# Transformer layers with sparse attention, gated mixing and mixture of experts

A Trainium2 kernel in raw Bass, and a series of changes to it. Each change is traced through the code, then its result is given.

The program is recorded first: each of five `Queue` objects (`pe`, `act`, `dve`, `pool`, `sp`) collects waits and instructions, and `emit_all` then writes each list onto its engine. A token is a counter, a value and a loop, and cross-engine order is kept by waits on such tokens. `sp` streams weights into the slots of `RING`, the tensor engine multiplies into eight PSUM banks, the vector and scalar engines empty them, mostly into regions of `AR`, and `pool` computes the reciprocal roots of `pow_rstd` by `ALU.pow`. The experts run in `Fori` loops, where a loop token waits for `it * step` plus an offset and a `Lag` token refers to the previous pass. An "after" op waits for the total that a loop with a run-time count has reached.

## The inputs

The reference program's inputs, by name, type and shape:

~~~text
x: float32 [1, 512, 1024]
rel_bias: float32 [32, 8]
norm_mix_pre: float32 [1, 1024]
norm_mix_post: float32 [1, 1024]
norm_ffn_pre: float32 [1, 1024]
norm_ffn_post: float32 [1, 1024]
w_in: float32 [1, 1024, 2328]
cmp_pos_k: float32 [1, 32, 64]
cmp_w1_k: float32 [1, 2048, 256]
cmp_w2_k: float32 [1, 256, 64]
cmp_pos_v: float32 [1, 32, 64]
cmp_w1_v: float32 [1, 2048, 256]
cmp_w2_v: float32 [1, 256, 64]
gmlp_ln_g: float32 [1, 512]
gmlp_ln_b: float32 [1, 512]
gmlp_w_s: float32 [1, 8, 128, 128]
gmlp_b_s: float32 [1, 8, 128]
w_out: float32 [1, 1024, 1024]
w_gate_up: float32 [1, 1024, 5632]
w_down: float32 [1, 2816, 1024]
p_2: float32 [1, 1, 512, 256]
positions_2: int32 [1, 512]
attn_norm_2: float32 [1, 1024]
w_in_2: float32 [1, 1024, 2048]
q_norm_2: float32 [1, 64]
k_norm_2: float32 [1, 64]
lam_q1_2: float32 [1, 64]
lam_k1_2: float32 [1, 64]
lam_q2_2: float32 [1, 64]
lam_k2_2: float32 [1, 64]
subln_2: float32 [1, 128]
w_pool_2: float32 [1, 4, 128, 128]
pool_scale_2: float32 [1, 512]
w_out_2: float32 [1, 1024, 1024]
ffn_norm_2: float32 [1, 1024]
w_router_2: float32 [1, 1024, 32]
b_router_2: float32 [1, 32]
w_gate_2: float32 [1, 32, 1024, 1024]
b_gate_2: float32 [1, 32, 1024]
w_up_2: float32 [1, 32, 1024, 1024]
b_up_2: float32 [1, 32, 1024]
w_down_2: float32 [1, 32, 1024, 1024]
b_down_2: float32 [1, 32, 1024]
ple_gate_norm_2: float32 [1, 1024]
w_ple_gate_2: float32 [1, 1024, 1024]
w_ple_proj_2: float32 [1, 256, 1024]
ple_post_norm_2: float32 [1, 1024]
~~~

## The kernel

This version passes the check below. Parts that the changes do not touch are left out, as marked.

~~~python
import math
from contextlib import ExitStack
import numpy as np
import concourse.bass as bass
from concourse import mybir
F32 = mybir.dt.float32
BF16 = mybir.dt.bfloat16
I32 = mybir.dt.int32
U32 = mybir.dt.uint32
ALU = mybir.AluOpType
ACT = mybir.ActivationFunctionType
AX = mybir.AxisListType
NEG = -1e30
EPS = 1e-6
FF = 2816
NE = 32
NOV = 16
NBLK = NE + NOV
FREQ = (500000.0 ** (-np.arange(0, 16, 2, dtype=np.float32) / 16)).astype(np.float32)
class Ctr:
    def __init__(self, sem):
        self.sem, self.n = sem, 0
    def up(self, k, loop=None):
        self.n += k
        return (self, self.n, loop)
class Loop:
    def __init__(self, count):
        self.count, self.marks, self.step = count, {}, {}
class Lag:
    def __init__(self, loop, name):
        self.loop, self.name = loop, name
class Queue:
    def __init__(self, name, sem):
        self.name, self.ctr, self.ops, self.seen, self.loop = name, Ctr(sem), [], {}, None
    def wait(self, *tokens):
        for t in tokens:
            if t is None:
                continue
            if isinstance(t, (list, tuple)) and not (len(t) == 3 and isinstance(t[0], Ctr)):
                self.wait(*t)
                continue
            if self.loop is None and not isinstance(t, Lag):
                if self.seen.get(t[0], 0) >= t[1]:
                    continue
                self.seen[t[0]] = t[1]
            self.ops.append(("wait", t))
    def do(self, f, *tokens, chain=True, inc=True):
        self.wait(*tokens)
        if chain and self.ctr.n:
            self.wait((self.ctr, self.ctr.n, self.loop))
        if not inc:
            self.ops.append(("do", f, None, 0))
            return None
        self.ops.append(("do", f, self.ctr.sem, 1))
        return self.ctr.up(1, self.loop)
    def dma(self, f, ctr, *tokens):
        self.wait(*tokens)
        self.ops.append(("do", f, ctr.sem, 16))
        return ctr.up(16, self.loop)
    def last(self):
        return (self.ctr, self.ctr.n, self.loop)
def bc(v, n):
    return v.unsqueeze(len(v.shape)).broadcast_to(list(v.shape) + [n])
def mid(v, n):
    return v.unsqueeze(1).broadcast_to([v.shape[0], n] + list(v.shape[1:]))
def program(nc, A, dbg=None):
    ctx = ExitStack()
    with ctx:
        def sb(name, shape, dt=F32):
            return ctx.enter_context(nc.sbuf_tensor(name, shape, dt))
        def sem(name):
            return ctx.enter_context(nc.semaphore(name))
        SLOT = 2048
        NS = 12
        RING = sb("RING", [128, NS, SLOT])
        X = sb("X", [128, 4, 1024])
        CST = sb("CST", [128, 384])
        IDT, TRIU = CST[:, 0:128], CST[:, 128:256]
        GT = sb("GT", [128, 88])
        SMALL = sb("SMALL", [128, 320])
        NAR = nc.sbuf_bytes_remaining // 4 - 320
        AR = sb("AR", [128, NAR])
        SELB = sb("SELB", [128, 128 + NBLK + 16], BF16)
        IDX = sb("IDX", [128, 64 + 16 + 16 + 8], I32)
        MX8 = sb("MX8", [128, 4, 8])
        MI8 = sb("MI8", [128, 4, 8], U32)
        PS = [ctx.enter_context(nc.psum_tensor(f"PS{i}", [128, 512], F32)) for i in range(8)]
        xs_d = nc.dram_tensor("xs_scr", [512, 1024], F32).ap()
        y_d = nc.dram_tensor("y_scr", [NBLK * 128, 1024], F32).ap()
        slot_d = nc.dram_tensor("slot_scr", [128 * 64, 1], I32).ap()
        pe, act, dve, pool, sp = (Queue(n, sem("q_" + n)) for n in ("pe", "act", "dve", "pool", "sp"))
        queues = [pe, act, dve, pool, sp]
        pool.settle, sp.settle = sem("settle_pool"), sem("settle_sp")
        pe.settle = act.settle = dve.settle = None
        counters = [q.ctr for q in queues]
        def dsem(name):
            c = Ctr(sem("d_" + name))
            counters.append(c)
            return c
        def barrier(*extra):
            toks = [q.last() for q in queues if q.ctr.n]
            for q in queues:
                q.wait(*toks, *extra)
        def probe(name, view, tok):
            if dbg is not None and name in dbg:
                c = dsem("dbg_" + name)
                sp.dma(lambda e, it: e.dma_start(dbg[name], view), c, tok)
                sp.wait((c, c.n, None))
        slot_sem = [dsem(f"w{i}") for i in range(NS)]
        slot_free = [None] * NS
        ring_pos = [0]
        ring_n = [NS - 2]
        def load(*parts):
            s = ring_pos[0] % ring_n[0]
            ring_pos[0] += 1
            sp.wait(slot_free[s])
            tok = None
            flat = RING[:, s, :]
            for dst, src in parts:
                tok = sp.dma(lambda e, it, d=dst(flat), r=src: e.dma_start(d, r), slot_sem[s])
            return s, flat, tok
        def chunk(src, k0, nk, c0, nc_):
            d = lambda f: f[:, 0:nk * nc_].rearrange("p (k n) -> p k n", k=nk)
            r = src[k0 * 128:(k0 + nk) * 128, c0:c0 + nc_].rearrange("(k p) n -> p k n", p=128)
            s, flat, tok = load((d, r))
            return s, d(flat), tok
        def mm(out, a, b, start=True, stop=True, toks=(), inc=False):
            pe.wait(*toks)
            return pe.do(lambda e, it: e.matmul(out, a, b, start=start, stop=stop), chain=False, inc=inc)
        def tr(out, a, ident, inc=False):
            return pe.do(lambda e, it: e.transpose(out, a, ident), chain=False, inc=inc)
        free = [None] * 8
        def ar(off, n, p0=0, p1=128):
            assert off + n <= NAR, (off + n, NAR)
            return AR[p0:p1, off:off + n]
        def cols(off, a, n):
            return ar(off, a * n).rearrange("p (a n) -> p a n", a=a)
        d_c = dsem("c")
        d_x = [dsem(f"x{i}") for i in range(4)]
        t_x = [sp.dma(lambda e, it, i=i: e.dma_start(X[:, i, :], A["x"][0, i * 128:(i + 1) * 128, :]), d_x[i])
               for i in range(4)]
        act.dma(lambda e, it: e.dma_start(CST[:, 0:384], A["c_cst"]), d_c)
        GR = ar(0, 128, 0, 84)
        gains = ["norm_mix_pre", "norm_ffn_pre", "attn_norm_2", "ffn_norm_2", "ple_gate_norm_2"]
        for n, g in enumerate(gains):
            act.dma(lambda e, it, n=n, g=g: e.dma_start(
                AR[n * 8:n * 8 + 8, 0:128], A[g].rearrange("o (a b) -> (o a) b", b=128)), d_c)
        act.dma(lambda e, it: e.dma_start(AR[40:44, 0:128], A["pool_scale_2"].rearrange("o (a b) -> (o a) b", b=128)), d_c)
        for r0, nm in ((44, "cmp_pos_k"), (60, "cmp_pos_v")):
            act.dma(lambda e, it, r0=r0, nm=nm: e.dma_start(
                AR[r0:r0 + 16, 0:128], A[nm].rearrange("o (a b) d -> (o a) (b d)", b=2)), d_c)
        act.dma(lambda e, it: e.dma_start(AR[76:84, 0:128], A["gmlp_b_s"].rearrange("o g t -> (o g) t")), d_c)
        OH = RING[:, NS - 1, 0:576].bitcast(BF16)
        for part in range(3):
            act.dma(lambda e, it, part=part: e.dma_start(
                AR[32 * part:32 * part + 32, 128:136], A["rel_bias"]), d_c)
        t_c = act.dma(lambda e, it: e.dma_start(OH[0:97, 0:1152], A["c_oh"].bitcast(BF16)), d_c)
        mh = pool.do(lambda e, it: e.memset(SMALL[:, 0:8], -0.5))
        R4, SS4, M4 = SMALL[:, 8:12], SMALL[:, 12:16], SMALL[:, 16:20]
        NEGH = SMALL[:, 0:4]
        pe.wait(t_c)
        t = tr(PS[7][:, 0:84], GR, IDT[0:84, 0:84], inc=True)
        t_g = dve.do(lambda e, it: e.tensor_copy(GT[:, 0:84], PS[7][:, 0:84]), t)
        free[7] = t_g
        def pow_rstd(width, ssv, outv, mv, scale, eps, t_ss):
            t1 = dve.do(lambda e, it: e.tensor_scalar(mv, ssv, scale, eps, ALU.mult, ALU.add), t_ss)
            return pool.do(lambda e, it: e.tensor_tensor(outv, mv, SMALL[:, 0:1].broadcast_to([128, width]) if width != 4 else NEGH, ALU.pow), t1, mh)
        DG = SMALL[:, 0:0]
        def rms_T(JUNK, DIAG, XT, gcol, t_in, busy, banks=(0, 1)):
# ... lines 170 to 177 left out
            for j in range(8):
                b = banks[j % len(banks)]
                pe.wait(t_d, free[b])
                for i in range(4):
                    t = mm(PS[b][:, i * 128:(i + 1) * 128], X[:, i, j * 128:(j + 1) * 128], DIAG[:, i, :],
                           inc=(i == 3))
                if j % 2 == 0:
                    free[b] = act.do(lambda e, it, j=j, b=b: e.activation(XT[:, j, :], PS[b][:, :], ACT.Copy, scale=GT[:, gcol + j:gcol + j + 1]),
                                     t, t_g, busy, chain=False)
                else:
                    free[b] = dve.do(lambda e, it, j=j, b=b: e.tensor_scalar(XT[:, j, :], PS[b][:, :], GT[:, gcol + j:gcol + j + 1], None, ALU.mult),
                                     t, t_g, busy, chain=False)
                out.append(free[b])
            return out
        def ws_tile(bank, parts, m0, mw, XT, t_xt):
            pe.wait(free[bank])
            n, total = 0, sum(v.shape[1] for _, v, _ in parts)
            for s, v, tok in parts:
                pe.wait(tok)
                for k in range(v.shape[1]):
                    t = mm(PS[bank][0:mw, :], v[:, k, m0:m0 + mw], XT[:, n, :], n == 0, n == total - 1,
                           toks=(t_xt[n],), inc=(n == total - 1))
                    n += 1
            return t
        def tm_tile(out, bank, parts, c0, cw, XT, i, t_xt):
            pe.wait(free[bank])
            n, total = 0, sum(v.shape[1] for _, v, _ in parts)
            for s, v, tok in parts:
                pe.wait(tok)
                for k in range(v.shape[1]):
                    t = mm(out, XT[:, n, i * 128:(i + 1) * 128], v[:, k, c0:c0 + cw], n == 0, n == total - 1,
                           toks=(t_xt[n],), inc=(n == total - 1))
                    n += 1
            return t
        def release(parts, tok):
            for s, _, _ in parts:
                slot_free[s] = tok
        o = 256
        XT = cols(o, 8, 512); o_xt = o; o += 4096
        QT = cols(o, 4, 512); o_qt = o; o += 2048
        KT4 = cols(o, 4, 512); o += 2048
        U = cols(o, 4, 512); o_u = o; o += 2048
        V = cols(o, 4, 512); o_v = o; o += 2048
        VS = cols(o, 4, 128); o += 512
        VWG = cols(o, 4, 152); o += 608
        BC = ar(o, 1024).rearrange("p (i h c) -> p i h c", i=4, h=8); o_bc = o; o += 1024
        WK = ar(o, 3072); o_wk = o; o += 3072
        KC = ar(o, 64); o += 64
        VC = ar(o, 512).rearrange("p (g h d) -> p g h d", g=2, h=4); o += 512
        DIAG = cols(o, 4, 128); o += 512
        ATS = ar(o, 256); o += 256
        ROWS = ar(o, 1024); o += 1024
        BF = RING[:, NS - 2:NS, :].rearrange("p a n -> p (a n)").rearrange("p (h k) -> p h k", h=8)
        TB = AR[0:96, 128:136]
# ... lines 232 to 266 left out
        WIN = A["w_in"][0]
        parts = [chunk(WIN, 0, 4, 512, 512), chunk(WIN, 4, 4, 512, 512)]
        KCT = [WK[:, 0:512], WK[:, 512:1024]]
        KK = [cols(o_u, 2, 512), cols(o_u + 1024, 2, 512)]
        BLK = [ar(o_v + 1024 * n, 1024).rearrange("p (k g c) -> p k g c", k=16, g=2) for n in range(2)]
# ... lines 272 to 285 left out
                    def f(e, it, n=n, par=par, r=r):
                        src = KK[n][64 * par:64 * par + 64, :, :].rearrange("p g (c k s) -> p s k g c", k=8, s=2)[:, par, :, :, r:r + 31]
                        pos = GT[64 * par:64 * par + 64, 44 + 16 * n + 8 * r:52 + 16 * n + 8 * r]
                        pos = pos.unsqueeze(2).unsqueeze(3).broadcast_to([64, 8, 2, 31])
                        return e.tensor_tensor(BLK[n][64 * par:64 * par + 64, 8 * r:8 * r + 8, :, 0:31], src, pos, ALU.add)
# ... lines 291 to 321 left out
        HID = [ar(o_wk + 1024 + 128 * n, 128).rearrange("p (m g c) -> p m g c", m=2, g=2) for n in range(2)]
        t_w2 = []
        W2 = [ar(o_wk + 1280, 256).rearrange("p (m d) -> p m d", m=2), ar(o_wk + 1536, 128).rearrange("p (m d) -> p m d", m=2)]
        HIDR = ar(o_wk + 1664, 512).rearrange("p (x r c) -> p x r c", x=4, r=4)
# ... lines 326 to 330 left out
        for n, nm in enumerate(("cmp_w1_k", "cmp_w1_v")):
# ... lines 332 to 334 left out
            for m in range(2):
                for k in range(16):
                    s, v, tok = cks[k // 8]
                    pe.wait(tok)
                    t = mm(PS[b][:, m * 64:m * 64 + 62].rearrange("p (g c) -> p g c", g=2),
                           v[:, k % 8, m * 128:(m + 1) * 128], BLK[n][:, k, :, 0:31], k == 0, k == 15, inc=(k == 15))
# ... lines 341 to 351 left out
            else:
# ... lines 353 to 358 left out
                for g in range(2):
                    for h in range(4):
                        tv = dve.do(lambda e, it, g=g, h=h: e.tensor_copy(
                            VC[32 * h:32 * h + 32, g, h, :], PS[2][32 * h:32 * h + 32, 64 * g:64 * g + 64]), t, chain=(g == 0 and h == 0))
                free[2] = t_vc = tv
        t_cmp_pe = pe.last()
        d_r = dsem("rows")
        LNG = ROWS[:, 0:512]
        LNB = ROWS[:, 512:1024]
        act.dma(lambda e, it: e.dma_start(LNG, A["gmlp_ln_g"].broadcast_to([128, 512])), d_r)
        t_rows = act.dma(lambda e, it: e.dma_start(LNB, A["gmlp_ln_b"].broadcast_to([128, 512])), d_r)
        LNS, LNM, LNV = ATS[:, 0:4], ATS[:, 4:8], ATS[:, 8:12]
        for half in range(2):
            c0 = 1304 + 512 * half
            parts = [chunk(WIN, 0, 4, c0, 512), chunk(WIN, 4, 4, c0, 512)]
            for i in range(4):
                b = 4 + i if half == 0 else i
                t = tm_tile(PS[b][:, :], b, parts, 0, 512, XT, i, t_xt)
                if half == 0:
                    free[b] = t_u = act.do(lambda e, it, i=i, b=b: e.activation(U[:, i, :], PS[b][:, :], ACT.Gelu_apprx_tanh), t, t_cmp_pe)
                else:
                    free[b] = t_v = act.do(lambda e, it, i=i, b=b: e.activation(V[:, i, :], PS[b][:, :], ACT.Gelu_apprx_tanh, accum_out=LNS[:, i:i + 1]), t, t_cmp_pe)
            release(parts, t)
        t_win_pe = t
        t = dve.do(lambda e, it: e.tensor_scalar(LNM, LNS, 1.0 / 512, None, ALU.mult), t_v)
        for i in range(4):
# ... lines 385 to 392 left out
        MIX = cols(o_xt, 4, 1024)
        WS8 = ar(o_wk + 1024, 1024).rearrange("p (g s) -> p g s", g=8)
        WST = ar(o_wk + 2048, 1024).rearrange("p (g s) -> p g s", g=8)
        d_ws = dsem("ws")
        t_ws = act.dma(lambda e, it: e.dma_start(WS8, A["gmlp_w_s"][0].rearrange("g t s -> t g s")), d_ws, t_cmp_pe)
        for hb in range(2):
            b = 6 + hb
            pe.wait(free[b], t_ws)
            for g in range(4):
                t = tr(PS[b][:, g * 128:(g + 1) * 128], WS8[:, 4 * hb + g, :], IDT, inc=(g == 3))
            free[b] = t_wst = dve.do(lambda e, it, hb=hb, b=b: e.tensor_tensor(
                WST[:, 4 * hb:4 * hb + 4, :], PS[b][:, :].rearrange("p (g s) -> p g s", g=4), mid(TRIU, 4), ALU.mult), t)
        for g in range(8):
            b = 4 + g // 2
            if g % 2 == 0:
                pe.wait(free[b], t_wst, t_zv)
            t = mm(PS[b][:, (g % 2) * 256:(g % 2) * 256 + 256].rearrange("p (n d) -> p n d", n=4), WST[:, g, :],
                   V[:, :, g * 64:(g + 1) * 64], inc=True)
            for gg in (g - 1, g) if g % 2 else ():
                free[b] = t_gm = dve.do(lambda e, it, g=gg, b=b: e.scalar_tensor_tensor(
                    MIX[:, :, 512 + g * 64:576 + g * 64], PS[b][:, (g % 2) * 256:(g % 2) * 256 + 256].rearrange("p (n d) -> p n d", n=4),
                    GT[:, 76 + g:77 + g], U[:, :, g * 64:(g + 1) * 64], ALU.add, ALU.mult), t, t_win_pe, chain=False)
        probe("V", ar(o_v, 2048), t_gm)
        probe("QT", ar(o_qt, 2048), t_gm)
        probe("KC", KC, t_gm)
        probe("VC", VC, t_gm)
        probe("BF", BF, t_gm)
        probe("BC", BC, t_gm)
        LG = [WK[:, 512 * n:512 * n + 512] for n in range(2)]
        PX = [WK[:, 1024 + 512 * n:1536 + 512 * n] for n in range(2)]
        PT = [WK[:, 2048 + 512 * n:2560 + 512 * n] for n in range(2)]
        GATE = VWG[:, :, 128:152].rearrange("p i (h b) -> p i h b", b=3)
        WST_done = pe.last()
        pt_busy = [WST_done, WST_done]
        px_busy = [None, None]
        for i in range(4):
# ... lines 429 to 435 left out
            for par in range(2):
                b = (0, 6)[par] + z
                pe.wait(free[b], t_kc, t_q)
                for h in range(par, 8, 2):
                    g = h // 4
                    t = mm(PS[b][:, (h // 2) * 32:(h // 2) * 32 + 32], QT[64 * par:64 * par + 64, h // 2, i * 128:(i + 1) * 128],
                           KC[64 * par:64 * par + 64, g * 32:g * 32 + 32], inc=(h >= 6))
                free[b] = dve.do(lambda e, it, lg=lg, b=b, i=i, par=par: e.tensor_tensor(
                    lg[:, par::2, :], PS[b][:, 0:128].rearrange("p (h c) -> p h c", h=4), BC[:, i, par::2, :], ALU.add), t, t_gm)
            dve.do(lambda e, it, lg=lg: e.tensor_reduce(mx, lg, AX.X, ALU.max))
            dve.do(lambda e, it: e.tensor_scalar(mx, mx, -1e29, None, ALU.max))
# ... lines 447 to 458 left out
            for hb in range(2):
                t = mm(PS[4 + z][:, hb * 256:(hb + 1) * 256], PT[z][:, hb * 128:(hb + 1) * 128],
                       VC[:, hb, :, :], inc=(hb == 1))
            pt_busy[z] = t
            free[4 + z] = t_o = dve.do(lambda e, it, i=i, z=z: e.tensor_tensor(
                MIX[:, i, 0:512].rearrange("p (h d) -> p h d", h=8),
                PS[4 + z][:, :].rearrange("p (h d) -> p h d", h=8), bc(cf, 64), ALU.mult), t, tcf)
        probe("OC", MIX, t_o)
        def attention(units, banks, LG, PX, PT, NM, RS, lg_busy, px_busy, pt_busy, t_start):
            S, T, O = banks
            st = {}
            N = len(units)
# ... lines 471 to 511 left out
        RS = ATS[:, 80:144]
        RI = ATS[:, 144:208]
# ... lines 514 to 520 left out
                    def fin(m, ps, t, te, i=i, h=h, br=br):
                        dve.do(lambda e, it: e.reciprocal(RI[:, m:m + 1], RS[:, m:m + 1]), te, chain=False)
                        dve.do(lambda e, it: e.tensor_tensor(RI[:, m:m + 1], RI[:, m:m + 1], GATE[:, i, h, 1 + br:2 + br], ALU.mult), t_sg)
                        dst = MIX[:, i, h * 64:(h + 1) * 64]
                        return dve.do(lambda e, it: e.scalar_tensor_tensor(dst, ps[:, 0:64], RI[:, m:m + 1], dst, ALU.mult, ALU.add), t)
# ... lines 526 to 543 left out
        def proj_all(parts_of, XTv, t_xt_, nk, banks_of):
            res = []
            for half in range(2):
                banks = banks_of[half]
                n = 0
                for (k0, kn) in parts_of:
                    part = yield (half, k0, kn)
                    s, v, tok = part
                    pe.wait(tok)
                    for k in range(kn):
                        for i in range(4):
# ... lines 555 to 562 left out
        def run_proj(W, kparts, XTv, t_xt_, nk, banks_of):
            g = proj_all(kparts, XTv, t_xt_, nk, banks_of)
            try:
                ask = next(g)
                while True:
                    half, k0, kn = ask
                    ask = g.send(chunk(W, k0, kn, 512 * half, 512))
            except StopIteration as e:
                return e.value
        def post_norm_add(res, banks_of, GROW, JUNK, t_row):
            SSP = SMALL[:, 20:28]
# ... lines 574 to 591 left out
        MIXT = cols(o_u, 8, 512)
        t_mt = mixT(MIXT, MIX, 8, [t_mix, t_gm])
        act.wait(dve.last(), t_gm)
        t_row = act.dma(lambda e, it: e.dma_start(ROWS, A["norm_mix_post"].broadcast_to([128, 1024])), d_r, t_zv)
        K8 = [(0, 4), (4, 4)]
# ... lines 597 to 600 left out
        HIDT = cols(4096, 22, 512)
# ... lines 602 to 610 left out
        WGU = A["w_gate_up"][0]
# ... lines 612 to 642 left out
        Z = cols(o, 4, 2048); o_z = o; o += 8192
        QT2 = cols(o, 4, 512); o += 2048
        KT2 = cols(o, 4, 512); o += 2048
        WB = ar(o, 3072); o += 3072
        DIAG3 = cols(o, 4, 128); o += 512
        AT2 = ar(o, 512); o += 512
        SUB = ar(o, 128); o += 128
        QKN = ar(o, 128); o += 128
        MF = RING[:, NS - 2, 0:512]
        BAND = RING[:, NS - 1, 0:1536].rearrange("p (g a n) -> p g a n", g=4, a=3)
        LAMV = RING[:, NS - 2, 512:768]
        WPL = RING[:, NS - 2, 1024:1536].rearrange("p (g d) -> p g d", g=4)
        POSI = IDX[:, 96:100]
# ... lines 656 to 682 left out
        MIXU = XT3
        PLT = [WB[:, 0:512], WB[:, 512:1024]]
# ... lines 685 to 702 left out
        LM = AT2[:, 0:8]
# ... lines 704 to 714 left out
        PF = AT2[:, 8:12]
        ANG = AT2[:, 128:160].rearrange("p (i f) -> p i f", i=4)
        KR = AT2[:, 160:192].rearrange("p (i f) -> p i f", i=4)
        COS = AT2[:, 192:224].rearrange("p (i f) -> p i f", i=4)
        SIN = AT2[:, 224:256].rearrange("p (i f) -> p i f", i=4)
        FRQ = CST[:, 256:264]
        MAGIC = 12582912.0
# ... lines 722 to 736 left out
        SQ = AT2[:, 256:320].rearrange("p (i a) -> p i a", i=4)
        SR = AT2[:, 320:384].rearrange("p (i a) -> p i a", i=4)
        JK = WB[:, 1024:2048]
# ... lines 740 to 745 left out
        ROT = WB[:, 2048:2560].rearrange("p (n a f) -> p n a f", n=4, a=16)
# ... lines 747 to 769 left out
        MX = Z[:, :, 0:512]
# ... lines 771 to 775 left out
        SO = AT2[:, 16:32]
# ... lines 777 to 783 left out
                    def fin(m, ps, t, te, i=i, h=h, c=c):
                        dve.do(lambda e, it: e.reciprocal(RI2[:, m:m + 1], RS2[:, m:m + 1]), te, t_tr, chain=False)
                        dst = MX[:, i, h * 128:(h + 1) * 128]
                        if c == 0:
                            return dve.do(lambda e, it: e.tensor_scalar(dst, ps[:, 0:128], RI2[:, m:m + 1], None, ALU.mult), t)
                        dve.do(lambda e, it: e.tensor_scalar(RI2[:, m:m + 1], RI2[:, m:m + 1], LM[:, 5:6], None, ALU.mult), t_lam)
                        tt = dve.do(lambda e, it: e.scalar_tensor_tensor(dst, ps[:, 0:128], RI2[:, m:m + 1], dst, ALU.mult, ALU.add), t)
                        dve.do(lambda e, it: e.tensor_tensor_reduce(out=DIAG3[:, 0, :], in0=dst, in1=dst, scale=1.0, scalar=0.0,
                                                                   op0=ALU.mult, op1=ALU.add, accum_out=SO[:, 4 * i + h:4 * i + h + 1]))
                        return tt
# ... lines 794 to 816 left out
        EMB = cols(o, 4, 1024); o_emb = o; o += 4096
        XG = ar(o, 1024); o += 1024
        XGT = cols(o, 8, 128); o += 1024
        T1 = ar(o, 512); o += 512
        T2 = ar(o, 512); o += 512
        HH = ar(o, 1024); o += 1024
        HT = cols(o, 8, 128); o += 1024
        YY = ar(o, 1024); o += 1024
        B3 = ar(o, 1536).bitcast(BF16); o += 1536
        RT = ar(o, 2048); o_rt = o; o += 2048
        DIAG4 = cols(o, 4, 128); o += 512
        WR = RT[:, 0:256].rearrange("p (k e) -> p k e", k=8)
        BR = RT[:, 256:288]
        LGT = RT[:, 288:416].rearrange("p (i e) -> p i e", i=4)
        OHK = RT[:, 416:928].rearrange("p (i k e) -> p i k e", i=4, k=4)
        MSK = RT[:, 928:992].bitcast(BF16).rearrange("p (i e) -> p i e", i=4)
        ONB = RT[:, 992:1120].bitcast(BF16)
        POSE = RT[:, 1120:1248].rearrange("p (i e) -> p i e", i=4)
        QE = RT[:, 1248:1376].rearrange("p (i e) -> p i e", i=4)
        BLE = RT[:, 1376:1504].rearrange("p (i e) -> p i e", i=4)
        TMPE = RT[:, 1504:1632].rearrange("p (i e) -> p i e", i=4)
        OVB = RT[:, 1632:1664]
        OVC = RT[:, 1664:1668]
        BLKK = RT[:, 1668:1684].rearrange("p (i k) -> p i k", i=4)
        POSK = RT[:, 1684:1700].rearrange("p (i k) -> p i k", i=4)
        SIX = RT[:, 1700:1716].rearrange("p (i k) -> p i k", i=4)
        DST = RT[:, 1716:1732].rearrange("p (i k) -> p i k", i=4)
        GK = RT[:, 1732:1748].rearrange("p (i k) -> p i k", i=4)
        GS = RT[:, 1748:1752]
        CMPB = RT[0:32, 1752:1768]
        EOV = RT[0:1, 1768:1800]
        IOTE = CST[:, 264:296]
        TRI32 = CST[0:32, 296:328]
        IOT16 = CST[:, 328:344]
        IOTB = CST[:, 344:345]
        TRI32I = CST[0:32, 345:377]
        SIXI = IDX[:, 64:80].rearrange("p (i k) -> p i k", i=4)
        DSTI = IDX[:, 80:96].rearrange("p (i k) -> p i k", i=4)
        TOK = IDX[:, 100:104]
        EOVI = SMALL[0:1, 64:96].bitcast(I32)
        GKEEP = SMALL[:, 96:112].rearrange("p (i k) -> p i k", i=4)
        DSTK = SMALL[:, 112:128].bitcast(U32)
        LIST = SMALL[:, 128:192].bitcast(I32)
        SELN = SELB[:, 128:128 + NBLK]
        LCOL = SMALL[:, 192:193].bitcast(I32)
        d_rt = dsem("rt")
        act.dma(lambda e, it: e.dma_start(WR, A["w_router_2"][0].rearrange("(k p) e -> p k e", p=128)), d_rt)
        act.dma(lambda e, it: e.dma_start(BR, A["b_router_2"].broadcast_to([128, 32])), d_rt)
        act.dma(lambda e, it: e.dma_start(ONB, A["c_onb"].bitcast(BF16)), d_rt)
        t_rt = act.dma(lambda e, it: e.dma_start(TOK, A["c_tok"]), d_rt)
        d_bi = dsem("bias")
        BRAW = [HH, YY, XG]
        BR2 = cols(o_emb, 3, 1024)
        for w, nm in enumerate(("b_gate_2", "b_up_2", "b_down_2")):
            for part in range(3):
                t_bi = act.dma(lambda e, it, w=w, nm=nm, part=part: e.dma_start(
                    BRAW[w][32 * part:32 * part + 32, :], A[nm][0]), d_bi)
        d_zero = dsem("zero")
        d_y = dsem("y")
        tz = pool.do(lambda e, it: e.memset(EMB[:, 3, :], 0.0))
        tzi = pool.do(lambda e, it: e.memset(IDX[:, 0:64], 0))
        t_zs = act.dma(lambda e, it: e.dma_start(slot_d.rearrange("(p b) o -> p (b o)", b=64), IDX[:, 0:64]), d_zero, tzi)
        for b in range(NOV):
            t_zy = act.dma(lambda e, it, b=b: e.dma_start(y_d[(NE + b) * 128:(NE + b + 1) * 128, :], EMB[:, 3, :]), d_y if b == 0 else d_zero, tz)
        t_xt = rms_T(cols(o_emb, 2, 1024).rearrange("p a n -> p (a n)"), DIAG4, XT4, 24, t_x, None)
        pe.wait(t_rt, free[2])
        for i in range(4):
            for k in range(8):
                t = mm(PS[2][:, 32 * i:32 * i + 32], XT4[:, k, i * 128:(i + 1) * 128], WR[:, k, :], k == 0, k == 7, inc=(k == 7), toks=(t_xt[k],))
        free[2] = dve.do(lambda e, it: e.tensor_tensor(LGT, PS[2][:, 0:128].rearrange("p (i e) -> p i e", i=4), mid(BR, 4), ALU.add), t, t_rt)
        d_xs = [dsem("xs0"), dsem("xs1")]
        t_xs = [None, None]
        for i in range(4):
            z = i % 2
            t = act.do(lambda e, it, i=i, z=z: e.activation((HT if z else XGT).rearrange("p a n -> p (a n)"), X[:, i, :], ACT.Copy, scale=R4[:, i:i + 1]), t_xs[z], chain=False)
            t_xs[z] = act.dma(lambda e, it, i=i, z=z: e.dma_start(xs_d[i * 128:(i + 1) * 128, :], (HT if z else XGT).rearrange("p a n -> p (a n)")), d_xs[z], t)
        for i in range(4):
            dve.do(lambda e, it, i=i: e.max(MX8[:, i, :], LGT[:, i, :]))
# ... lines 895 to 908 left out
        for i in range(4):
            for j in range(i + 1):
                t = mm(PS[3][:, 32 * i:32 * i + 32], ONB[:, 128:256] if j == i else ONB[:, 0:128], MSK[:, j, :], j == 0, j == i, inc=(j == i))
        for j in range(4):
            t = mm(PS[3][0:32, 160:161], MSK[:, j, :], ONB[:, 0:1], j == 0, j == 3, inc=(j == 3))
        CT = OVC[0:32, 0:1]
        dve.do(lambda e, it: e.tensor_copy(POSE, PS[3][:, 0:128].rearrange("p (i e) -> p i e", i=4)), t)
        t = free[3] = dve.do(lambda e, it: e.tensor_copy(OVC[0:32, 1:2], PS[3][0:32, 160:161]))
        def steps(dst, src, tmp, lims):
            dve.do(lambda e, it: e.tensor_scalar(dst, src, lims[0], None, ALU.is_ge))
            for v in lims[1:]:
                dve.do(lambda e, it, v=v: e.tensor_scalar(tmp, src, v, None, ALU.is_ge))
                t = dve.do(lambda e, it: e.tensor_tensor(dst, dst, tmp, ALU.add))
            return t
# ... lines 923 to 977 left out
        PP = cols(o_rt, 4, 256)
        PPT = cols(o_rt + 1024, 2, 512)
        d_p = dsem("p")
        t_p = act.dma(lambda e, it: e.dma_start(PP, A["p_2"][0, 0].rearrange("(i p) c -> p i c", p=128)), d_p, t_dst, t_gk, t_sel, t_eov)
        ROWP = XT4.rearrange("p a n -> p (a n)")[:, 0:1024]
# ... lines 983 to 986 left out
        SSP = SMALL[:, 20:28]
# ... lines 988 to 1000 left out
        d_xg = dsem("xg")
        sp.wait(*[f for f in slot_free if f is not None])
        all_now = [q.last() for q in queues]
        for q in (pe, act, dve, pool):
            q.wait(*all_now, t_li, t_b3, t_sel, t_eov, t_emb, t_xs[0], t_xs[1], t_sc, t_zy, t_bi)
        pool.dma(lambda e, it: e.indirect_dma_start(XG, None, xs_d, bass.IndirectOffsetOnAxis(LIST[:, 0:1], 0)), d_xg)
        GX = GT[:, 24:32]
        def xg_T(t_xg, banks, t_bank, t_xgt_busy):
            tt = []
            for hb in range(2):
                b = banks[hb]
                pe.wait(t_xg, t_bank[hb])
                for j in range(4):
                    t = tr(PS[b][:, j * 128:(j + 1) * 128], XG[:, (4 * hb + j) * 128:(4 * hb + j + 1) * 128], IDT, inc=(j == 3))
                tt.append(dve.do(lambda e, it, hb=hb, b=b: e.tensor_tensor(
                    XGT[:, 4 * hb:4 * hb + 4, :], PS[b][:, :].rearrange("p (j n) -> p j n", j=4), bc(GX[:, 4 * hb:4 * hb + 4], 128), ALU.mult), t, t_xgt_busy))
            return t, tt
# ... lines 1018 to 1023 left out
        WG, WU, WD = A["w_gate_2"][0], A["w_up_2"][0], A["w_down_2"][0]
        def experts(count, base):
# ... lines 1026 to 1031 left out
            lag = lambda name: Lag(lp, name)
            def mark(name, tok):
                lp.marks[name] = tok
                return tok
# ... lines 1036 to 1041 left out
                def rd(e, it):
                    ex[0] = e.value_load(EOVI[0:1, bass.ds(it, 1)], min_val=0, max_val=NE - 1)
                    return None
# ... lines 1045 to 1148 left out
        YG = [RING[:, n // 2, (n % 2) * 1024:(n % 2) * 1024 + 1024] for n in range(8)]
# ... lines 1150 to 1170 left out
        WPG = A["w_ple_gate_2"][0]
# ... lines 1172 to 1181 left out
        SG = [RING[:, 4 + n, :] for n in range(4)]
        for i in range(4):
            for half in range(2):
# ... lines 1185 to 1190 left out
                t = dve.do(lambda e, it, sg=sg, xv=xv: e.tensor_tensor(xv, xv, sg, ALU.add), t_xt)
            t_out = sp.dma(lambda e, it, i=i: e.dma_start(A["out"][0, i * 128:(i + 1) * 128, :], X[:, i, :]), d_o, t)
        sp.wait(t_out)
        with nc.Block() as block:
            def run(q, eng):
                emit_all(q, eng)
            @block.sync
            def _(eng):
                run(sp, eng)
            @block.tensor
            def _(eng):
                run(pe, eng)
            @block.scalar
            def _(eng):
                run(act, eng)
            @block.vector
            def _(eng):
                run(dve, eng)
            @block.gpsimd
            def _(eng):
                run(pool, eng)
def emit_all(q, eng):
    q.base = {}
    emit2(q, eng, q.ops, None, None)
def emit2(q, eng, ops, it, loop):
    i = 0
    while i < len(ops):
        op = ops[i]
        kind = op[0]
        if kind == "wait":
            t = op[1]
            lag = 0
            if isinstance(t, Lag):
                t, lag = t.loop.marks[t.name], 1
            ctr, val, where = t
            if where is not None and where is loop:
                step = where.step[ctr]
                assert val - lag * step > 0, (val, step)
                eng.wait_ge(ctr.sem, it * step + (val - lag * step))
                if q.settle is not None:
                    eng.sem_inc(q.settle, 1)
            else:
                eng.wait_ge(ctr.sem, val)
        elif kind == "do":
            ins = op[1](eng, it)
            if op[2] is not None:
                ins.then_inc(op[2], op[3])
        elif kind == "set":
            op[1](eng, it)
        elif kind == "after":
            lp = op[1]
            nn = eng.value_load(lp.count, min_val=0, max_val=NOV - 1)
            for ctr, _ in op[2]:
                step = lp.step[ctr]
                if step:
                    eng.wait_ge(ctr.sem, nn * step + lp.start[ctr])
                    if q.settle is not None:
                        eng.sem_inc(q.settle, 1)
        elif kind == "bump":
            eng.sem_inc(op[1], 1)
        else:
            lp = op[1]
            j = next(n for n in range(i, len(ops)) if ops[n][0] == "end" and ops[n][1] is lp)
            body = ops[i + 1:j]
            if isinstance(lp.count, int):
                with eng.Fori(0, lp.count) as r:
                    emit2(q, eng, body, r, lp)
            else:
                nn = eng.value_load(lp.count, min_val=0, max_val=NOV - 1)
                with eng.If(nn > 0):
                    with eng.Fori(0, nn) as r:
                        emit2(q, eng, body, r, lp)
            i = j
        i += 1
def t5_onehot():
    d = np.arange(1152) - 511
    n = np.maximum(d, 0)
    nf = np.maximum(n, 16).astype(np.float32)
    large = 16 + (np.log(nf / np.float32(16)) / np.float32(math.log(8.0)) * np.float32(16)).astype(np.int32)
    b = np.where(n < 16, n, np.minimum(large, 31))
    oh = np.zeros((97, 1152), np.float32)
    for r in range(3):
        oh[32 * r + b, np.arange(1152)] = (d >= 0)
    oh[96] = d < 0
    return oh
def constants():
    bf = lambda a: (np.ascontiguousarray(a, np.float32).view(np.uint32) >> 16).astype(np.uint16)
    p = np.arange(128)
    c = np.zeros((128, 384), np.float32)
    c[:, 0:128] = np.eye(128)
    c[:, 128:256] = p[:, None] <= p[None, :]
    c[:, 256:264] = FREQ
    c[:, 264:296] = np.arange(32)
    c[0:32, 296:328] = np.arange(32)[:, None] < np.arange(32)[None, :]
    c[:, 328:344] = np.arange(16)
    c[:, 344] = p % 32
    c[0:32, 345:377] = np.arange(32)[:, None] <= np.arange(32)[None, :]
    c[:, 377] = 1.0
    mask = np.zeros((128, 512), np.float32)
    mask[:, 384:512] = np.where(p[None, :] <= p[:, None], 0.0, NEG)
    band = np.zeros((128, 4, 3, 128), np.float64)
    s, t = p[:, None], p[None, :]
    for g, w in enumerate((2, 4, 8, 16)):
        inside = (s <= t) & (s > t - w)
        band[:, g, 0] = inside / np.minimum(t + 1, w) - (s == t)
        band[:, g, 1] = inside / w - (s == t)
        band[:, g, 2] = (s - 128 > t - w) / w
    onb = np.zeros((128, 256), np.float32)
    onb[:, 0:128] = 1
    onb[:, 128:256] = s < t
    tok = (np.arange(4)[None, :] * 128 + p[:, None]).astype(np.int32)
    return {"c_cst": c, "c_oh": bf(t5_onehot()), "c_mask": mask,
            "c_band": band.reshape(128, 1536).astype(np.float32), "c_onb": bf(onb), "c_tok": tok}
def kernel(**inputs):
    import concourse.bacc as bacc
    from concourse.bass_utils import run_bass_kernel_spmd
    nc = bacc.Bacc("TRN2", target_bir_lowering=False, num_devices=1)
    arrays, args = {}, {}
    everything = {k: np.ascontiguousarray(v) for k, v in inputs.items()}
    everything.update(constants())
    for name, a in everything.items():
        arrays[name] = a
        args[name] = nc.dram_tensor(name, a.shape, mybir.dt.from_np(a.dtype), kind="ExternalInput").ap()
    args["out"] = nc.dram_tensor("out", (1, 512, 1024), F32, kind="ExternalOutput").ap()
    program(nc, args)
    r = run_bass_kernel_spmd(nc, [arrays], core_ids=[0])
    return r.results[0]["out"]
~~~

## The check

Each version is built for the chip and then run in the instruction-level simulator with its race detector on. The run must end, and the outputs must be finite and agree with the reference within bounds. A version can fail by a data race (a PSUM bank conflict among them), a semaphore race, a deadlock, NaN or inf, wrong values, a read of memory that it has not written, or a refusal by the build. The simulator fills memory that was never written with NaN and refuses most reads of bytes that still belong to an earlier tile.

## Change 1, to the kernel above

~~~diff
--- before.py
+++ after.py
@@ -154,7 +154,7 @@
         for part in range(3):
             act.dma(lambda e, it, part=part: e.dma_start(
                 AR[32 * part:32 * part + 32, 128:136], A["rel_bias"]), d_c)
-        t_c = act.dma(lambda e, it: e.dma_start(OH[0:97, 0:1152], A["c_oh"].bitcast(BF16)), d_c)
+        t_c = act.dma(lambda e, it: e.dma_start(OH[0:97, 0:1152], A["c_oh"]), d_c)
         mh = pool.do(lambda e, it: e.memset(SMALL[:, 0:8], -0.5))
         R4, SS4, M4 = SMALL[:, 8:12], SMALL[:, 12:16], SMALL[:, 16:20]
         NEGH = SMALL[:, 0:4]
@@ -1244,8 +1244,6 @@
                 step = lp.step[ctr]
                 if step:
                     eng.wait_ge(ctr.sem, nn * step + lp.start[ctr])
-                    if q.settle is not None:
-                        eng.sem_inc(q.settle, 1)
         elif kind == "bump":
             eng.sem_inc(op[1], 1)
         else:
@@ -1274,7 +1272,8 @@
     oh[96] = d < 0
     return oh
 def constants():
-    bf = lambda a: (np.ascontiguousarray(a, np.float32).view(np.uint32) >> 16).astype(np.uint16)
+    import ml_dtypes
+    bf = ml_dtypes.bfloat16
     p = np.arange(128)
     c = np.zeros((128, 384), np.float32)
     c[:, 0:128] = np.eye(128)
@@ -1299,8 +1298,8 @@
     onb[:, 0:128] = 1
     onb[:, 128:256] = s < t
     tok = (np.arange(4)[None, :] * 128 + p[:, None]).astype(np.int32)
-    return {"c_cst": c, "c_oh": bf(t5_onehot()), "c_mask": mask,
-            "c_band": band.reshape(128, 1536).astype(np.float32), "c_onb": bf(onb), "c_tok": tok}
+    return {"c_cst": c, "c_oh": t5_onehot().astype(bf), "c_mask": mask,
+            "c_band": band.reshape(128, 1536).astype(np.float32), "c_onb": onb.astype(bf), "c_tok": tok}
 def kernel(**inputs):
     import concourse.bacc as bacc
     from concourse.bass_utils import run_bass_kernel_spmd
~~~

The change stores `c_oh` and `c_onb` as ml_dtypes bfloat16, drops the bitcast on the `c_oh` load only, and removes the `settle` increment after the waits of an "after" op. Two things are to be checked: whether source and destination dtypes and shapes agree in the loads of `OH` and `ONB`, and whether `pool` and `sp` work following an "after" op stays ordered behind its `eng.wait_ge`.

`t5_onehot()` returns 97 by 1152 elements and `onb` is 128 by 256. `.astype(bf)` keeps both shapes, and `mybir.dt.from_np(a.dtype)` declares both DRAM tensors as bfloat16. `OH` is 576 fp32 words of `RING` seen as 1152 bfloat16 columns; `ONB` is `RT[:, 992:1120]`, 128 words or 256 columns. The `c_oh` load is bfloat16 to bfloat16, and the bitcast kept on `c_onb` turns 2-byte elements into the same 2-byte type. Neither load asks the `act` queue for a cast, and the values 0 and 1 are exact.

In an "after" op each `eng.wait_ge(ctr.sem, nn * step + lp.start[ctr])` is still written on the queue's own stream before its next op. The Trainium skill ("DMA: Bandwidth & Descriptors") says that a DMA's semaphore wait is taken by the issuing sequencer before dispatch. The dropped increments went to `settle_pool` and `settle_sp`, which are bare semaphores. Both wait branches of `emit2` name `ctr.sem`, the semaphore of a `Ctr`, so no comparison used the lost counts and no order is lost.

Verdict: it passes the check.

Result: the version passed the check.

## Change 2, on top of change 1

~~~diff
--- before.py
+++ after.py
@@ -90,7 +90,7 @@
         slot_d = nc.dram_tensor("slot_scr", [128 * 64, 1], I32).ap()
         pe, act, dve, pool, sp = (Queue(n, sem("q_" + n)) for n in ("pe", "act", "dve", "pool", "sp"))
         queues = [pe, act, dve, pool, sp]
-        pool.settle, sp.settle = sem("settle_pool"), sem("settle_sp")
+        pool.settle = sp.settle = pool.ctr.sem
         pe.settle = act.settle = dve.settle = None
         counters = [q.ctr for q in queues]
         def dsem(name):
@@ -862,7 +862,7 @@
         d_rt = dsem("rt")
         act.dma(lambda e, it: e.dma_start(WR, A["w_router_2"][0].rearrange("(k p) e -> p k e", p=128)), d_rt)
         act.dma(lambda e, it: e.dma_start(BR, A["b_router_2"].broadcast_to([128, 32])), d_rt)
-        act.dma(lambda e, it: e.dma_start(ONB, A["c_onb"].bitcast(BF16)), d_rt)
+        act.dma(lambda e, it: e.dma_start(ONB, A["c_onb"]), d_rt)
         t_rt = act.dma(lambda e, it: e.dma_start(TOK, A["c_tok"]), d_rt)
         d_bi = dsem("bias")
         BRAW = [HH, YY, XG]
@@ -1227,8 +1227,8 @@
                 step = where.step[ctr]
                 assert val - lag * step > 0, (val, step)
                 eng.wait_ge(ctr.sem, it * step + (val - lag * step))
-                if q.settle is not None:
-                    eng.sem_inc(q.settle, 1)
+                if q.settle is not None and (i + 1 == len(ops) or ops[i + 1][0] != "wait"):
+                    eng.wait_ge(q.settle, 1)
             else:
                 eng.wait_ge(ctr.sem, val)
         elif kind == "do":
~~~

The change makes `q_pool` the `settle` semaphore of `pool` and `sp`, puts a wait for 1, instead of an increment, behind a loop wait that ends a run of waits, and loads `c_onb` without a bitcast. Two things are to be checked: whether `q_pool` has reached 1 whenever `eng.wait_ge(q.settle, 1)` runs, and whether every loop instruction stays ordered behind all the waits in front of it.

The first op of `pool` is `mh`, a memset of `SMALL[:, 0:8]` with no tokens; `self.ctr.n` is 0 there, so `do` adds no chain wait either. It issues unconditionally and raises `q_pool` to 1 on completion, whatever `sp` does. The increment after loop waits is replaced here, and the one after "after" waits is already gone in the version it starts from. `q_pool` is therefore raised by `pool` completions as `Ctr.up` counts them, and tokens on it keep their meaning. `eng.wait_ge(q.settle, 1)` only reads it, and `pool` itself has waited for `mh` in `pow_rstd` long before the loops.

Every loop token still emits `eng.wait_ge(ctr.sem, it * step + (val - lag * step))`, in list order, on the queue that carries the instruction. Only what stood between and behind these waits changed, so the instruction still follows all of them.

The `c_onb` array is bfloat16, 128 by 256, and `ONB` is 128 fp32 words seen as 256 bfloat16 columns. The load needs neither bitcast nor cast.

Verdict: it passes the check.

Result: the version passed the check.

## Change 3, to the kernel above

~~~diff
--- before.py
+++ after.py
@@ -154,7 +154,7 @@
         for part in range(3):
             act.dma(lambda e, it, part=part: e.dma_start(
                 AR[32 * part:32 * part + 32, 128:136], A["rel_bias"]), d_c)
-        t_c = act.dma(lambda e, it: e.dma_start(OH[0:97, 0:1152], A["c_oh"].bitcast(BF16)), d_c)
+        t_c = act.dma(lambda e, it: e.dma_start(OH[0:97, 0:1152], A["c_oh"]), d_c)
         mh = pool.do(lambda e, it: e.memset(SMALL[:, 0:8], -0.5))
         R4, SS4, M4 = SMALL[:, 8:12], SMALL[:, 12:16], SMALL[:, 16:20]
         NEGH = SMALL[:, 0:4]
@@ -862,7 +862,7 @@
         d_rt = dsem("rt")
         act.dma(lambda e, it: e.dma_start(WR, A["w_router_2"][0].rearrange("(k p) e -> p k e", p=128)), d_rt)
         act.dma(lambda e, it: e.dma_start(BR, A["b_router_2"].broadcast_to([128, 32])), d_rt)
-        act.dma(lambda e, it: e.dma_start(ONB, A["c_onb"].bitcast(BF16)), d_rt)
+        act.dma(lambda e, it: e.dma_start(ONB, A["c_onb"]), d_rt)
         t_rt = act.dma(lambda e, it: e.dma_start(TOK, A["c_tok"]), d_rt)
         d_bi = dsem("bias")
         BRAW = [HH, YY, XG]
@@ -1274,7 +1274,8 @@
     oh[96] = d < 0
     return oh
 def constants():
-    bf = lambda a: (np.ascontiguousarray(a, np.float32).view(np.uint32) >> 16).astype(np.uint16)
+    import ml_dtypes
+    bf = ml_dtypes.bfloat16
     p = np.arange(128)
     c = np.zeros((128, 384), np.float32)
     c[:, 0:128] = np.eye(128)
~~~

The change loads `c_oh` and `c_onb` without a bitcast and rebinds `bf` in `constants()` from a bit-shifting lambda to `ml_dtypes.bfloat16`, leaving the return statement as it was. Two things are to be checked: whether `bf(t5_onehot())` and `bf(onb)` return arrays of the full shape, and whether the dtypes of `A["c_oh"]` and `A["c_onb"]` match those of `OH` and `ONB`.

`bf` is now the scalar type `ml_dtypes.bfloat16`. Called on a NumPy array, that type converts the whole array to its dtype and returns an array, as NumPy's own scalar types do. `bf(t5_onehot())` is thus 97 by 1152 and `bf(onb)` is 128 by 256. Both hold only 0 and 1, which bfloat16 represents exactly, so the bits equal those of the upper half-words that the shift produced.

`kernel` declares each input with `mybir.dt.from_np(a.dtype)`, so `A["c_oh"]` and `A["c_onb"]` are bfloat16 access patterns. `OH` is `RING[:, NS - 1, 0:576].bitcast(BF16)`, where 576 words give 1152 columns, and the load fills `OH[0:97, 0:1152]`. `ONB` is `RT[:, 992:1120].bitcast(BF16)`, where 128 words give 256 columns over 128 partitions.

Both DMAs are issued on `act`. The Trainium skill ("DMA: Bandwidth & Descriptors") allows a cast only from GpSimd; with bfloat16 on both sides and equal shapes, each load is a plain copy.

Verdict: it passes the check.

Result: the version passed the check.

## Change 4, to the kernel above

~~~diff
--- before.py
+++ after.py
@@ -1244,8 +1244,6 @@
                 step = lp.step[ctr]
                 if step:
                     eng.wait_ge(ctr.sem, nn * step + lp.start[ctr])
-                    if q.settle is not None:
-                        eng.sem_inc(q.settle, 1)
         elif kind == "bump":
             eng.sem_inc(op[1], 1)
         else:
~~~

The change removes the `settle` increment that `pool` and `sp` issue after each wait of an "after" op, and keeps the one after loop waits. Two things are to be checked: whether instructions following an "after" op are still ordered behind its `eng.wait_ge` on `nn * step + lp.start[ctr]`, and whether no wait relies on the value that those increments gave `settle_pool` or `settle_sp`.

An "after" op loads `nn` from `lp.count` and emits `eng.wait_ge(ctr.sem, nn * step + lp.start[ctr])` for each counter with a nonzero `step`. A loop of `nn` passes adds `step` per pass to a counter that began at `lp.start[ctr]`, so each wait is met only when all passes have signalled. The waits remain, on the same engine and before the next entry of `ops`. For `sp` and for DMAs of `pool`, the Trainium skill ("DMA: Bandwidth & Descriptors") states that the issuing sequencer waits before it dispatches. A removed increment came after its wait and held nothing back.

`settle_pool` and `settle_sp` come from bare `sem(...)` calls. A token carries a `Ctr`, and a `Ctr` is made in `Queue.__init__` around a `q_` semaphore, in `dsem` around a `d_` one or in `ends` around an `e_` one. `emit2` calls `eng.wait_ge` in its "wait" and "after" branches, each time on `ctr.sem`. The increments kept after loop waits raise the settle semaphores as before, and a smaller total there meets no comparison.

Verdict: it passes the check.

Result: the version passed the check.

## Change 5, to the kernel above

~~~diff
--- before.py
+++ after.py
@@ -90,7 +90,7 @@
         slot_d = nc.dram_tensor("slot_scr", [128 * 64, 1], I32).ap()
         pe, act, dve, pool, sp = (Queue(n, sem("q_" + n)) for n in ("pe", "act", "dve", "pool", "sp"))
         queues = [pe, act, dve, pool, sp]
-        pool.settle, sp.settle = sem("settle_pool"), sem("settle_sp")
+        pool.settle = sp.settle = pool.ctr.sem
         pe.settle = act.settle = dve.settle = None
         counters = [q.ctr for q in queues]
         def dsem(name):
~~~

The change makes `q_pool`, the completion semaphore of the `pool` queue, the `settle` semaphore of both `pool` and `sp`, and leaves the `eng.sem_inc(q.settle, 1)` calls in place. Two things are to be checked: whether `q_pool` equals the count kept in `pool.ctr` wherever a token on it is waited for, and whether increments of `q_pool` from `sp` and `pool` are ordered against its waits.

`Queue.do` pairs one `then_inc` with one `self.ctr.up(1, self.loop)`, so token `n` on `pool.ctr` stands for `n` completed instructions. `eng.sem_inc(q.settle, 1)` now also adds 1 to `q_pool`, without any `up`. After `k` such increments, a wait for `n` passes when only `n - k` instructions of `pool` have completed; one increment is enough to lose the newest.

Before the expert loops, `for q in (pe, act, dve, pool)` makes four queues wait for `all_now`. `sp` is not among them; it waits for the entries of `slot_free` and can enter its loop while `pool` is still in the work before it. Each loop wait that `sp` passes then raises `q_pool`.

`pow_rstd` lets `dve` write the mean, lets `pool` write the power into `outv`, such as `R4` in `SMALL`, after `t1`, and returns the `pool` token. That token is what holds a later vector read of `R4` behind the write. With the count inflated, `dve` goes straight from `t1` to the read, and the write of `SMALL` by `pool` follows with nothing ordering the two.

Verdict: it fails with a data race.

Result: the version failed with a data race.

~~~text
RaceCondition: Single-core race (core 0)
WRITE(SMALL) without proper synchronization with prior op READ(SMALL) which is DVE instruction #947, but this WRITE is only synchronized with DVE instructions through #946.
Prior Instruction I-6743 : DVE TensorScalarPtr wait:S[q_dve]>=832 out=[dt.float32@AR_set+4096:[[23424, 128], [1, 512]]] in=[dt.float32@PS0_set:[[512, 128], [1, 512]], dt.float32@SMALL_set+8:[[320, 128], [1, 1]], dt.float32@AR_set:[[23424, 128], [1, 512]]] op0=AluOpType.mult reverse0=False op1=AluOpType.mult reverse1=False apply_transpose=False is_tensor_scalar_addr=False is_scalar_tensor_tensor=True is_tensor_tensor_scan=False negate_second_output=False  update:S[q_dve]++1
[cut]
~~~

## Change 6, on top of change 2

~~~diff
--- before.py
+++ after.py
@@ -406,12 +406,12 @@
             b = 4 + g // 2
             if g % 2 == 0:
                 pe.wait(free[b], t_wst, t_zv)
-            t = mm(PS[b][:, (g % 2) * 256:(g % 2) * 256 + 256].rearrange("p (n d) -> p n d", n=4), WST[:, g, :],
-                   V[:, :, g * 64:(g + 1) * 64], inc=True)
-            for gg in (g - 1, g) if g % 2 else ():
-                free[b] = t_gm = dve.do(lambda e, it, g=gg, b=b: e.scalar_tensor_tensor(
-                    MIX[:, :, 512 + g * 64:576 + g * 64], PS[b][:, (g % 2) * 256:(g % 2) * 256 + 256].rearrange("p (n d) -> p n d", n=4),
-                    GT[:, 76 + g:77 + g], U[:, :, g * 64:(g + 1) * 64], ALU.add, ALU.mult), t, t_win_pe, chain=False)
+            c = (g % 2) * 256
+            t = mm(PS[b][:, c:c + 256].rearrange("p (n d) -> p n d", n=4), WST[:, g, :], V[:, :, g * 64:(g + 1) * 64], inc=True)
+            t_gm = dve.do(lambda e, it, g=g, b=b, c=c: e.scalar_tensor_tensor(
+                MIX[:, :, 512 + g * 64:576 + g * 64], PS[b][:, c:c + 256].rearrange("p (n d) -> p n d", n=4),
+                GT[:, 76 + g:77 + g], U[:, :, g * 64:(g + 1) * 64], ALU.add, ALU.mult), t, t_win_pe, chain=False)
+            free[b] = t_gm
         probe("V", ar(o_v, 2048), t_gm)
         probe("QT", ar(o_qt, 2048), t_gm)
         probe("KC", KC, t_gm)
~~~

The change issues the `scalar_tensor_tensor` for each `g` straight after that group's matmul, instead of issuing both of a bank's after its second matmul. Two things are to be checked: whether the matmul for odd `g` and the vector read for even `g` are kept apart in `PS[b]`, and whether the final `t_gm` covers all writes of `MIX` that later work reads.

`b = 4 + g // 2` gives `g` = 0 and `g` = 1 the same `PS[4]`, a tile of 128 partitions by 512 fp32, which is 2048 bytes per partition or one whole bank. The even matmul writes columns 0 to 255 and the odd one 256 to 511. `pe.wait(free[b], t_wst, t_zv)` runs only when `g % 2 == 0`, so the matmul for `g` = 1 follows the one for `g` = 0 with no wait on the vector queue. The new `scalar_tensor_tensor` for `g` = 0 waits for `t`, the token of matmul 0, and for the earlier `t_win_pe`. Nothing orders its read of `PS[4]` against matmul 1's write of `PS[4]`.

Disjoint columns do not help. "PSUM — Partial Sum Buffer" in the Trainium skill forbids two engines on one bank and quadrant at the same time, and both instructions cover all four quadrants. A chip can report a collision and return wrong data.

The last `t_gm` holds: each vector instruction adds 1 to `q_dve`, so waiting for the eighth count covers all eight 64-column writes of `MIX`. The race in bank 4 already stands at the first pair.

Verdict: it fails with a data race.

Result: the version failed with a data race.

~~~text
PsumBankConflict: PSUM bank conflict (core 0): DVE READ(PS4) and the earlier PE WRITE(PS4) both use PSUM bank 4, partitions 0-31, and nothing orders them: the earlier instruction is PE instruction #686 and engine DVE is only synchronized with PE instructions through #685. Two engines may not access one 2048-byte PSUM bank within the same 32-partition quadrant at the same time, reads included and whether or not their bytes overlap (here partitions 0-127 on PE and 0-127 on DVE): the bank is one single-ported RAM per partition and the hardware does not arbitrate. On trn2 the NEFF runs to completion and NRT reports TRAINIUM_NC_ERROR_TYPE_PSUM_COLLISION (NRT_EXEC_COMPLETED_WITH_ERR, code 1004), a colliding read can return corrupted data and a colliding Activation or DVE write is mostly dropped; measured for every pairing of a PE write, an Activation read or write and a DVE read or write in one block, clean across quadrants and across banks. Order the two with a semaphore wait, or put them on different banks. (neuron-cc's scheduler fences such pairs, in a pass concourse does not run; Tile serializes the accesses to each PSUM bank.)
[cut]
~~~
